# mLSTM decode branch: earlier staging of the sample tokens' k and q rows through DRAM, with the input-gate factor moved from k to v

A Trainium2 kernel in Tile, reviewed for correctness before it was run.

## The reference

~~~python
import math
import jax, jax.numpy as jnp
from jax import lax
import numpy as np
D_MODEL = 2048
BATCH = 1
SEQ = 256
DEPTH = 1
DEC_BATCH = 8
DEC_SEQ = 1
PAST_LEN = 2048
PAGE_SIZE = 128
D_MIX = D_MODEL
RG_WIDTH = D_MIX // 2
RG_BLOCKS = 8
RG_BLOCK = RG_WIDTH // RG_BLOCKS
CONV_W = 4
RG_C = 8.0
ML_HEADS = 4
ML_WIDTH = D_MIX - RG_WIDTH
ML_DV = ML_WIDTH // ML_HEADS
ML_DK = ML_DV // 2
ML_CHUNK = 64
N_MEM = 256
XA_HEADS = 4
XA_DH = D_MODEL // XA_HEADS
D_FF = -(-8 * D_MODEL // (3 * 256)) * 256
EPS = 1e-6
NEG = -1e30
OFF_RGX = 0
OFF_RGG = OFF_RGX + RG_WIDTH
OFF_Q = OFF_RGG + RG_WIDTH
OFF_K = OFF_Q + ML_HEADS * ML_DK
OFF_V = OFF_K + ML_HEADS * ML_DK
OFF_O = OFF_V + ML_WIDTH
OFF_I = OFF_O + ML_WIDTH
OFF_F = OFF_I + ML_HEADS
IN_W = OFF_F + ML_HEADS
kernel_name = "hymba_rglru_mlstm_memxattn_decode_step"
def rmsnorm(x, g):
    xf = x.astype(jnp.float32)
    y = xf * lax.rsqrt(jnp.mean(xf * xf, axis=-1, keepdims=True) + EPS)
    return (y * g.astype(jnp.float32)).astype(x.dtype)
def causal_conv(x, buf, w, b):
    L = x.shape[1]
    xp = jnp.concatenate([buf.astype(x.dtype), x], axis=1)
    y = b + sum(xp[:, j:j + L] * w[j] for j in range(CONV_W))
    return y, xp[:, L:]
def block_diag(x, w, b):
    B, L, _ = x.shape
    xb = x.reshape(B, L, RG_BLOCKS, RG_BLOCK)
    return jnp.einsum('blnc,ncd->blnd', xb, w).reshape(B, L, RG_WIDTH) + b
def rglru(xr, r, i, lam, h0):
    log_a = -RG_C * r * jax.nn.softplus(-lam)
    a = jnp.exp(log_a)
    mult = jnp.sqrt(jnp.maximum(1.0 - jnp.exp(2.0 * log_a), 0.0))
    bx = mult * (i * xr)
    bx = bx.at[:, 0].add(a[:, 0] * h0)
    def comb(c1, c2):
        a1, b1 = c1
        a2, b2 = c2
        return a1 * a2, a2 * b1 + b2
    _, h = lax.associative_scan(comb, (a, bx), axis=1)
    return h, h[:, -1]
def mlstm(q, k, v, logi, logf, C0, n0, m0):
    B, L = q.shape[0], q.shape[1]
    cs = min(ML_CHUNK, L)
    pad = (-L) % cs
    nc = (L + pad) // cs
    def prep(t, fill):
        t = jnp.moveaxis(t.astype(jnp.float32), 2, 1)
        widths = [(0, 0), (0, 0), (0, pad)] + [(0, 0)] * (t.ndim - 3)
        t = jnp.pad(t, widths, constant_values=fill)
        t = t.reshape(t.shape[:2] + (nc, cs) + t.shape[3:])
        return jnp.moveaxis(t, 2, 0)
    qs, ks, vs = prep(q, 0.0), prep(k, 0.0), prep(v, 0.0)
    lis, lfs = prep(logi, NEG), prep(logf, 0.0)
    causal = jnp.tril(jnp.ones((cs, cs), dtype=bool))
    def step(carry, inp):
        C, n, m = carry
        qc, kc, vc, li, lf = inp
        bcum = jnp.cumsum(lf, axis=-1)
        logD = bcum[..., :, None] - bcum[..., None, :] + li[..., None, :]
        logD = jnp.where(causal, logD, NEG)
        inter = bcum + m[..., None]
        m_t = jnp.maximum(inter, jnp.max(logD, axis=-1))
        D = jnp.exp(logD - m_t[..., None])
        sc = jnp.exp(inter - m_t)
        qk = jnp.einsum('bhtd,bhsd->bhts', qc, kc) * D
        num = sc[..., None] * jnp.einsum('bhtd,bhdv->bhtv', qc, C) + jnp.einsum('bhts,bhsv->bhtv', qk, vc)
        den = sc * jnp.einsum('bhtd,bhd->bht', qc, n) + jnp.sum(qk, axis=-1)
        den = jnp.maximum(jnp.abs(den), jnp.exp(-m_t))
        h = num / den[..., None]
        m_new = m_t[..., -1]
        w_end = jnp.exp(bcum[..., -1:] - bcum + li - m_new[..., None])
        dec = jnp.exp(bcum[..., -1] + m - m_new)
        C_new = dec[..., None, None] * C + jnp.einsum('bhs,bhsd,bhsv->bhdv', w_end, kc, vc)
        n_new = dec[..., None] * n + jnp.einsum('bhs,bhsd->bhd', w_end, kc)
        return (C_new, n_new, m_new), h
    carry0 = (C0.astype(jnp.float32), n0.astype(jnp.float32), m0.astype(jnp.float32))
    (C, n, m), hs = lax.scan(step, carry0, (qs, ks, vs, lis, lfs))
    hs = jnp.moveaxis(hs, 0, 2).reshape(B, ML_HEADS, nc * cs, ML_DV)[:, :, :L]
    return jnp.moveaxis(hs, 1, 2), C, n, m
def mem_kv(mem, g_mem, w_k, w_v):
    B = mem.shape[0]
    mn = rmsnorm(mem, g_mem)
    mk = (mn @ w_k).reshape(B, N_MEM, XA_HEADS, XA_DH)
    mv = (mn @ w_v).reshape(B, N_MEM, XA_HEADS, XA_DH)
    return mk, mv
def layer(x, conv_buf, h0, C0, n0, m0, mk, mv,
          g_mix, w_in, conv_w, conv_b, w_rg_a, b_rg_a, w_rg_x, b_rg_x, rg_lambda,
          b_ml_i, b_ml_f, g_rg_out, g_ml_out, w_out,
          g_xa, w_xa_q, w_xa_o, g_ffn, w_ffn_gate, w_ffn_up, w_ffn_down):
    B, L, _ = x.shape
    dt = x.dtype
    xn = rmsnorm(x, g_mix)
    z = xn @ w_in
    xr, conv_new = causal_conv(z[..., OFF_RGX:OFF_RGG], conv_buf, conv_w, conv_b)
    r = jax.nn.sigmoid(block_diag(xr, w_rg_a, b_rg_a).astype(jnp.float32))
    ig = jax.nn.sigmoid(block_diag(xr, w_rg_x, b_rg_x).astype(jnp.float32))
    h_rg, h_last = rglru(xr.astype(jnp.float32), r, ig, rg_lambda.astype(jnp.float32),
                         h0.astype(jnp.float32))
    y_rg = rmsnorm((h_rg.astype(dt) * jax.nn.gelu(z[..., OFF_RGG:OFF_Q])), g_rg_out)
    q = z[..., OFF_Q:OFF_K].reshape(B, L, ML_HEADS, ML_DK)
    k = z[..., OFF_K:OFF_V].reshape(B, L, ML_HEADS, ML_DK) * (ML_DK ** -0.5)
    v = z[..., OFF_V:OFF_O].reshape(B, L, ML_HEADS, ML_DV)
    logi = (z[..., OFF_I:OFF_F] + b_ml_i).astype(jnp.float32)
    logf = jax.nn.log_sigmoid((z[..., OFF_F:IN_W] + b_ml_f).astype(jnp.float32))
    h_ml, C_new, n_new, m_new = mlstm(q, k, v, logi, logf, C0, n0, m0)
    h_ml = rmsnorm(h_ml.astype(dt), g_ml_out.reshape(ML_HEADS, ML_DV)).reshape(B, L, ML_WIDTH)
    y_ml = h_ml * jax.nn.sigmoid(z[..., OFF_O:OFF_I])
    x = x + jnp.concatenate([y_rg, y_ml], axis=-1) @ w_out
    xq = (rmsnorm(x, g_xa) @ w_xa_q).reshape(B, L, XA_HEADS, XA_DH)
    s = jnp.einsum('blhd,bmhd->bhlm', xq, mk.astype(dt)).astype(jnp.float32) * (XA_DH ** -0.5)
    p = jax.nn.softmax(s, axis=-1).astype(dt)
    o = jnp.einsum('bhlm,bmhd->blhd', p, mv.astype(dt)).reshape(B, L, D_MODEL)
    x = x + o @ w_xa_o
    xf = rmsnorm(x, g_ffn)
    x = x + (jax.nn.silu(xf @ w_ffn_gate) * (xf @ w_ffn_up)) @ w_ffn_down
    return x, (h_last.astype(dt), conv_new.astype(dt), C_new.astype(dt), n_new.astype(dt), m_new.astype(dt))
def setup_inputs(seed: int = 0) -> dict:
    key = jax.random.key(seed)
    ks = jax.random.split(key, 40)
    f32 = jnp.float32
    nrm = lambda i, shape, s: jax.random.normal(ks[i], shape, f32) * s
    gain = lambda i, shape: 1.0 + 0.05 * jax.random.normal(ks[i], shape, f32)
    a0 = jax.random.uniform(ks[10], (DEPTH, RG_WIDTH), f32, 0.9, 0.999)
    return {
        "x_prompt": nrm(0, (BATCH, SEQ, D_MODEL), 1.0),
        "x_sample": nrm(1, (DEC_BATCH, DEC_SEQ, D_MODEL), 1.0),
        "mem_prompt": nrm(2, (BATCH, N_MEM, D_MODEL), 1.0),
        "state_rg_h": nrm(3, (DEPTH, DEC_BATCH, RG_WIDTH), 0.5),
        "state_rg_conv": nrm(4, (DEPTH, DEC_BATCH, CONV_W - 1, RG_WIDTH), 1.0),
        "state_ml_C": nrm(5, (DEPTH, DEC_BATCH, ML_HEADS, ML_DK, ML_DV), 0.1),
        "state_ml_n": nrm(6, (DEPTH, DEC_BATCH, ML_HEADS, ML_DK), 0.1),
        "state_ml_m": nrm(7, (DEPTH, DEC_BATCH, ML_HEADS), 1.0),
        "cache_mem_k": nrm(8, (DEPTH, DEC_BATCH, N_MEM, XA_HEADS, XA_DH), 1.0),
        "cache_mem_v": nrm(9, (DEPTH, DEC_BATCH, N_MEM, XA_HEADS, XA_DH), 1.0),
        "g_mix": gain(11, (DEPTH, D_MODEL)),
        "w_in": nrm(12, (DEPTH, D_MODEL, IN_W), D_MODEL ** -0.5),
        "conv_w": nrm(13, (DEPTH, CONV_W, RG_WIDTH), CONV_W ** -0.5),
        "conv_b": nrm(14, (DEPTH, RG_WIDTH), 0.02),
        "w_rg_a": nrm(15, (DEPTH, RG_BLOCKS, RG_BLOCK, RG_BLOCK), RG_BLOCK ** -0.5),
        "b_rg_a": nrm(16, (DEPTH, RG_WIDTH), 0.02),
        "w_rg_x": nrm(17, (DEPTH, RG_BLOCKS, RG_BLOCK, RG_BLOCK), RG_BLOCK ** -0.5),
        "b_rg_x": nrm(18, (DEPTH, RG_WIDTH), 0.02),
        "rg_lambda": jnp.log(a0) - jnp.log1p(-a0),
        "b_ml_i": nrm(19, (DEPTH, ML_HEADS), 0.1),
        "b_ml_f": 3.0 + jax.random.uniform(ks[20], (DEPTH, ML_HEADS), f32, 0.0, 3.0),
        "g_rg_out": gain(21, (DEPTH, RG_WIDTH)),
        "g_ml_out": gain(22, (DEPTH, ML_WIDTH)),
        "w_out": nrm(23, (DEPTH, D_MIX, D_MODEL), D_MIX ** -0.5),
        "g_xa": gain(24, (DEPTH, D_MODEL)),
        "g_mem": gain(25, (DEPTH, D_MODEL)),
        "w_xa_q": nrm(26, (DEPTH, D_MODEL, D_MODEL), D_MODEL ** -0.5),
        "w_xa_k": nrm(27, (DEPTH, D_MODEL, D_MODEL), D_MODEL ** -0.5),
        "w_xa_v": nrm(28, (DEPTH, D_MODEL, D_MODEL), D_MODEL ** -0.5),
        "w_xa_o": nrm(29, (DEPTH, D_MODEL, D_MODEL), D_MODEL ** -0.5),
        "g_ffn": gain(30, (DEPTH, D_MODEL)),
        "w_ffn_gate": nrm(31, (DEPTH, D_MODEL, D_FF), D_MODEL ** -0.5),
        "w_ffn_up": nrm(32, (DEPTH, D_MODEL, D_FF), D_MODEL ** -0.5),
        "w_ffn_down": nrm(33, (DEPTH, D_FF, D_MODEL), D_FF ** -0.5),
        "g_final": gain(34, (D_MODEL,)),
    }
def reference(x_prompt, x_sample, mem_prompt, state_rg_h, state_rg_conv, state_ml_C, state_ml_n,
              state_ml_m, cache_mem_k, cache_mem_v,
              g_mix, w_in, conv_w, conv_b, w_rg_a, b_rg_a, w_rg_x, b_rg_x, rg_lambda,
              b_ml_i, b_ml_f, g_rg_out, g_ml_out, w_out,
              g_xa, g_mem, w_xa_q, w_xa_k, w_xa_v, w_xa_o,
              g_ffn, w_ffn_gate, w_ffn_up, w_ffn_down, g_final):
    dt = x_prompt.dtype
    xp, xs = x_prompt, x_sample
    Bp = xp.shape[0]
    p_st, s_st, p_mk, p_mv = [], [], [], []
    for l in range(DEPTH):
        w = (g_mix[l], w_in[l], conv_w[l], conv_b[l], w_rg_a[l], b_rg_a[l], w_rg_x[l], b_rg_x[l],
             rg_lambda[l], b_ml_i[l], b_ml_f[l], g_rg_out[l], g_ml_out[l], w_out[l],
             g_xa[l], w_xa_q[l], w_xa_o[l], g_ffn[l], w_ffn_gate[l], w_ffn_up[l], w_ffn_down[l])
        mk, mv = mem_kv(mem_prompt, g_mem[l], w_xa_k[l], w_xa_v[l])
        xp, st_p = layer(xp,
                         jnp.zeros((Bp, CONV_W - 1, RG_WIDTH), dt),
                         jnp.zeros((Bp, RG_WIDTH), dt),
                         jnp.zeros((Bp, ML_HEADS, ML_DK, ML_DV), dt),
                         jnp.zeros((Bp, ML_HEADS, ML_DK), dt),
                         jnp.zeros((Bp, ML_HEADS), dt),
                         mk, mv, *w)
        p_st.append(st_p)
        p_mk.append(mk)
        p_mv.append(mv)
        xs, st_s = layer(xs, state_rg_conv[l], state_rg_h[l], state_ml_C[l], state_ml_n[l],
                         state_ml_m[l], cache_mem_k[l], cache_mem_v[l], *w)
        s_st.append(st_s)
    y_prompt = rmsnorm(xp, g_final)
    y_sample = rmsnorm(xs, g_final)
    stk = lambda lst, j: jnp.stack([s[j] for s in lst], axis=0)
    return (y_prompt, y_sample,
            stk(p_st, 0), stk(p_st, 1), stk(p_st, 2), stk(p_st, 3), stk(p_st, 4),
            jnp.stack(p_mk, axis=0), jnp.stack(p_mv, axis=0),
            stk(s_st, 0), stk(s_st, 1), stk(s_st, 2), stk(s_st, 3), stk(s_st, 4))
_drawn_inputs = setup_inputs
def setup_inputs(seed=0):
    import zlib
    import numpy as np
    out = dict(_drawn_inputs(seed))
    spreads = {}
    factors = {'b_rg_a': 8.0, 'b_rg_x': 7.852, 'g_ml_out': 3.479, 'g_xa': 8.0, 'g_ffn': 2.679}
    for name, (base, spread) in spreads.items():
        noise = np.random.default_rng([zlib.crc32(name.encode()), seed]).standard_normal(out[name].shape)
        drawn = base * np.exp(spread * noise) if base else spread * noise
        out[name] = __import__('jax').numpy.asarray(drawn.astype(out[name].dtype))
    for name, factor in factors.items():
        out[name] = (out[name] * factor).astype(out[name].dtype)
    return out
~~~

## The kernel before

This version passed the check below.

Parts that the change does not touch are left out, as marked.

~~~python
from contextlib import ExitStack
import numpy as np
import concourse.bass as bass
import concourse.tile as tile
from concourse import mybir
from concourse._compat import with_exitstack
from concourse.masks import make_identity
F32 = mybir.dt.float32
F32R = mybir.dt.float32r
I32 = mybir.dt.int32
AF = mybir.ActivationFunctionType
OP = mybir.AluOpType
AX = mybir.AxisListType
P = 128
D = 2048
KC = D // P
T = 256
NS = 8
N = T + NS
RGB = 8
H = 4
DFF = 5632
FPARTS = (16, 16, 12)
EPS = 1e-6
SLOT = 1088
ROW = 264
LEAD = 48
XSCALE = 512.0 ** -0.5
KSCALE = 128.0 ** -0.5
_V = {}
_o = 0
for _n, _w in (("g_mix", 16), ("g_xa", 16), ("g_mem", 16), ("g_ffn", 16), ("g_final", 16),
               ("cw", 32), ("cb", 8), ("ba", 8), ("bx", 8), ("lam", 8), ("g_rg", 8), ("g_ml", 8),
               ("bi", 1), ("bf", 1), ("m0", 8), ("h0", 64), ("n0", 32), ("cst", 192)):
    _V[_n] = (_o, _w)
    _o += _w
NV = _o
STEP = object()
TCKW = {"schedule_with_timeline_sim": True}
# ... lines 40 to 59 left out
def price_act(name, n, a, k):
    p = 0.12 + n * 0.00083
    if not isinstance(k.get("scale", 1.0), float):
        p += 0.07
    return p + (0.2 if "accum_out" in k else 0)
# ... lines 65 to 69 left out
def layer_kernel(ctx: ExitStack, tc, xT, memT, vec, wrg, w_in, w_out, w_q, w_k, w_v, w_o,
                 w_gu, w_d0, w_d1, w_d2, c0T, kcT, vcT,
                 o_y, o_h, o_cp, o_cs, o_pc, o_sc, o_sn, o_m, o_k, o_v):
    nc = tc.nc
    act, dve, pe = Engine(nc.scalar, price_act), Engine(nc.vector, price_dve), Engine(nc.tensor, price_pe)
    pool_e, sp = nc.gpsimd, nc.sync
    const = ctx.enter_context(tc.tile_pool(name="const", bufs=1))
    sb = ctx.enter_context(tc.tile_pool(name="sb", bufs=1))
    psm = ctx.enter_context(tc.tile_pool(name="psm", bufs=1, space=bass.MemoryType.PSUM))
    drm = ctx.enter_context(tc.tile_pool(name="drm", bufs=1, space=bass.MemoryType.DRAM))
# ... lines 80 to 91 left out
    def B(shape, dt=F32, skip=0):
        return view(sb.tile([P, SLOT], dt, tag="B", bufs=NB, name=nm("B")), shape, skip)
    def tmp(w=N, tag="t"):
        t = sb.tile([P, N], F32, tag=tag, bufs=NT if tag == "t" else NL, name=nm(tag))
        return t[:, :w]
    def ltmp(w=N):
        return tmp(w, "lt")
    class Arr:
# ... lines 100 to 105 left out
        def __call__(self, c):
            return self.tile(c // 4)[:, c % 4, :]
# ... lines 108 to 123 left out
    NB, NT, NL, NFL = 26, 6, 3, 2
    SLACK = 0.5
    POOLC = (6, 7, 14, 15)
    fin = {}
    steps = []
    LD, LS = 3, 1
    GATES = 8
    RGAT = (37, 37, 37, 38, 38, 38, 39, 39)
# ... lines 132 to 143 left out
    def raw_half(i, h):
        raws[i, h] = sb.tile([P, 1024], F32, tag="raw", bufs=5, name=nm("raw"))
        return raws[i, h]
    def split_half(i, h, parts=1, then=None):
# ... lines 148 to 151 left out
        w = sb.tile([P, 2 * SLOT], F32R, tag="W", bufs=4, name=nm("W"))
        nr = (hi - lo) // P
        rows = w[:, LEAD: LEAD + nr * ROW].rearrange("p (r x) -> p r x", x=ROW)
        raw = raws[i, h][:, : hi - lo].rearrange("p (r x) -> p r x", x=P)
        pieces = [slice(r, r + nr // parts) for r in range(0, nr, nr // parts)]
        fused = i == GATES
        with tc.high_priority():
            for k, r in enumerate(pieces):
                src, wh, low = raw[:, r, :], rows[:, r, 0:P], rows[:, r, P: 2 * P]
                if fused:
                    wh, low, src = wh[:, :, 0:64], wh[:, :, 64:P], src[:, :, 0:64]
# ... lines 163 to 185 left out
    class Gen:
        def __init__(self, g, prio=0):
            self.g, self.done, self.prio = g, False, prio
        def run(self, go):
            while not self.done and go():
                try:
                    y = next(self.g)
                except StopIteration:
                    self.done = True
                    break
                if y is STEP:
# ... lines 197 to 202 left out
    def pump(until):
        go = lambda: dve.clock < until and act.clock < until
        for x in list(gens):
            if x.prio < 0:
                with tc.high_priority():
                    x.run(lambda: True)
            else:
                x.run(go)
            if x.done and x in gens:
                gens.remove(x)
    def finish(cond):
        for _ in range(10000):
            if cond():
                return
            drip(True)
            pump(1e12)
        raise RuntimeError("side work does not end")
# ... lines 220 to 235 left out
    def bank(tag="mm"):
        return psm.tile([P, 512], F32, tag=tag, bufs=4, name=nm(tag))
    vecs = const.tile([P, NV], F32, name="vecs")
    act.dma_start(vecs[:, 0:16], vec[:, 0:16])
    ident = const.tile([P, P], F32, name="ident")
    make_identity(nc, ident)
    ones = const.tile([P, P], F32, name="ones")
    dve.memset(ones, 1.0)
    ones_r = const.tile([P, P], F32R, name="ones_r")
    dve.tensor_copy(ones_r, ones)
    ident_r = const.tile([4, H], F32R, name="ident_r")
    dve.tensor_copy(ident_r, ident[0:4, 0:H])
    warm_act = const.tile([P, 1], F32, name="warm_act")
    act.activation(warm_act, ones[:, 0:1], AF.Square)
    def warm(n, w=None):
        ps = bank()
        for _ in range(n):
            pe.matmul(ps[:, :P], ones if w is None else w.to_broadcast([P, P]), ones, start=True, stop=True)
    warm(8)
    mask = const.tile([P, P], F32, name="mask")
    pool_e.affine_select(out=mask, in_=ones, pattern=[[1, P]], compare_op=OP.is_ge, fill=0.0,
                         base=0, channel_multiplier=-1)
    def V(name, j=0, w=1):
        o = _V[name][0] + j
        return vecs[:, o: o + w]
    def ctile(w):
        t = sb.tile([P, 16], F32, tag="c", bufs=8, name=nm("c"))
# ... lines 263 to 273 left out
    WIN = (0, P, N - P)
    def token_sums(ps, acc, o=0, step=1):
        for j, w0 in enumerate(WIN if acc.shape[-1] == N else WIN[:2]):
            i = pe.matmul(ps[:, o + j * step: o + j * step + 1], acc[:, w0: w0 + P], ones[:, 0:1],
                          start=True, stop=True)
        return i
    def spread(ps, c, n=N):
        for j in range(2 if n == T else 3):
            lo, hi = (j * P, j * P + P) if j < 2 else (T, N)
            i = pe.matmul(ps[:, lo:hi], c[j].to_broadcast([P, P]), ident[:, P - (hi - lo):], start=True, stop=True)
        return i
    def rstd_from(acc, y, n, keep=None):
        w = acc.shape[-1]
        nw = 3 if w == N else 2
        ps = bank("ax")
        token_sums(ps, acc)
        v, r = ctile(nw), ctile(nw)
# ... lines 291 to 293 left out
        yield STEP
        ps = bank("ax")
        spread(ps, [r[:, j: j + 1] for j in range(nw)], w)
        act.activation(y, ps[:, :w], AF.Copy)
# ... lines 298 to 300 left out
    def rstd_wide(acc, y, n):
# ... lines 302 to 305 left out
        yield STEP
        ps = bank("ax")
        for k in range(2):
            last = pe.matmul(ps[:, :w], ones_r, hl[:, k], start=k == 0, stop=k == 1)
# ... lines 310 to 325 left out
    def split(h, l, x, g):
        act.activation(h, x, AF.Copy, scale=g)
        dve.scalar_tensor_tensor(l, x, g, h.bitcast(F32), op0=OP.mult, op1=OP.subtract)
    def rstd_fin(ps, sums):
# ... lines 330 to 336 left out
        with tc.issue_after(sums.ins):
            state_mm(1, 1)
            state_mm(2, 0)
            state_mm(2, 1)
        ps = bank("ax")
        cols = [r[:, j: j + 1] for j in range(3)]
        spread(ps, cols)
        fin["ps"] = ps
        ps = bank("ax")
        st["spread"] = spread(ps, cols)
        act.activation(rstd, ps[:, :N], AF.Copy)
    xres = const.tile([P, KC, N], F32, name="xres")
    acc_x = const.tile([P, N], F32, name="acc_x")
    rstd = const.tile([P, N], F32, name="rstd")
# ... lines 351 to 353 left out
    def rg_coef():
        c = const.tile([P, 2 * RGB], F32, name="rgc")
# ... lines 356 to 383 left out
    cpo = const.tile([P, RGB, 3], F32, name="cpo")
    cso = const.tile([P, RGB, NS, 3], F32, name="cso")
    hlast = const.tile([P, RGB, 1 + NS], F32, name="hlast")
    def evac_rgx(n):
        def f(ps):
            if "xr" not in rg:
                rg["xr"] = Arr(RGB)
            if ("zt", n // 3) not in rg:
                rg["zt", n // 3] = B([P, 3, 292])
# ... lines 393 to 404 left out
    def rg_conv(n):
# ... lines 406 to 415 left out
        dve.scalar_tensor_tensor(t[:, :288], zi[:, 2:290], w[2], t[:, :288], op0=OP.mult, op1=OP.add)
        xr = rg["xr"](n)
        dve.scalar_tensor_tensor(xr[:, :T], zi[:, 3:259], w[3], t[:, :T], op0=OP.mult, op1=OP.add)
        ts = t[:, 259:291].rearrange("p (b j) -> p b j", j=4)
        dve.scalar_tensor_tensor(xr[:, T:N].rearrange("p (b j) -> p b j", j=1), smp[:, :, 3:4], w[3],
                                 ts[:, :, 0:1], op0=OP.mult, op1=OP.add)
    def rg_gen():
# ... lines 423 to 435 left out
        for n in range(RGB):
# ... lines 437 to 441 left out
            xh, xl = x2[:, n % 2 * 2, :], x2[:, n % 2 * 2 + 1, :]
            act.activation(xh, rg["xr"](n), AF.Copy)
            dve.tensor_sub(xl, rg["xr"](n), xh.bitcast(F32))
            yield STEP
            for t, j, b in ((r, 0, "ba"), (ig, 1, "bx")):
                ps = bank("ax")
                w = gw[j, n // 4][:, n % 4, :]
                mm3(ps[:, :N], (w[:, 0:P], w[:, P:]), (xh, xl), True, True)
                last = act.activation(t(n), ps[:, :N], AF.Sigmoid, bias=V(b, n))
            yield 0.1
        yield STEP
        xr, c = rg["xr"], rg["c"]
        e2 = Arr(RGB)
        for q in range(2):
            for n in range(4 * q, 4 * q + 4):
                with tc.issue_after(last.ins):
                    act.activation(e2(n), r(n), AF.Exp, scale=c[:, 8 + n: 9 + n])
                    le = act.activation(r(n), r(n), AF.Exp, scale=c[:, n: n + 1])
            dve.tensor_scalar(e2.tile(q), e2.tile(q), 1.0, -1.0, op0=OP.min, op1=OP.add)
            dve.tensor_mul(ig.tile(q), ig.tile(q), xr.tile(q))
# ... lines 462 to 465 left out
        for q in range(2):
            with tc.issue_after(ml["emc"].ins):
                act.activation(e2.tile(q), e2.tile(q), AF.Sqrt, scale=-1.0)
            dve.tensor_mul(ig.tile(q), ig.tile(q), e2.tile(q))
# ... lines 470 to 472 left out
        for n in range(RGB):
            dve.tensor_tensor_scan(h(n)[:, :T], r(n)[:, :T], ig(n)[:, :T], 0.0, op0=OP.mult, op1=OP.add)
            yield 0.6
        h0 = V("h0", 0, 64).rearrange("p (n b) -> p n b", b=NS)
        for q in range(2):
            hq, rq_, iq = (t.tile(q)[:, :, T:N] for t in (h, r, ig))
            dve.tensor_mul(hq, rq_, h0[:, 4 * q: 4 * q + 4, :])
            dve.tensor_add(hq, hq, iq)
            act.activation(hlast[:, 4 * q: 4 * q + 4, :], h.tile(q)[:, :, T - 1: N], AF.Copy)
        pool_e.dma_start(o_h, hlast)
        pool_e.dma_start(o_cp, cpo)
        pool_e.dma_start(o_cs, cso)
        yield 0.3
    acc_rg = const.tile([P, N], F32, name="acc_rg")
# ... lines 487 to 497 left out
    def rg_out():
        rr = ltmp()
        wide = rstd_wide(acc_rg, rr, RGB * P)
        next(wide)
# ... lines 502 to 514 left out
    bcs = const.tile([P, H, 16], F32, name="bcs")
    def evac_if(ps):
        R = Arr(7)
# ... lines 518 to 528 left out
    mrow = const.tile([4, 1 + NS], F32, name="mrow")
    gcol = const.tile([P, 2, H], F32, name="gcol")
    emc = const.tile([P, 3 * H], F32, name="emc")
    den = const.tile([P, 3 * H], F32, name="den")
    def ml_gates():
        R = ml["R"]
# ... lines 535 to 542 left out
        dve.tensor_sub(lf, u, lf)
        one = ones[0:4, 0:1].to_broadcast([4, T])
        dve.tensor_tensor_scan(b[:, :T], one, lf[:, :T], 0.0, op0=OP.mult, op1=OP.add)
        dve.tensor_sub(g[:, :T], li[:, :T], b[:, :T])
        dve.tensor_tensor_scan(M[:, :T], g[:, :T], g[:, :T], 0.0, op0=OP.max, op1=OP.max)
        dve.tensor_add(b[:, :T], b[:, :T], M[:, :T])
        dve.tensor_scalar(M[:, :T], M[:, :T], -1.0, None, op0=OP.mult)
        mhl = ml["mhl"] = B([P, 2, T], F32R)[0:4]
        act.activation(mhl[:, 0], M[:, :T], AF.Copy)
        dve.tensor_sub(mhl[:, 1], M[:, :T], mhl[:, 0].bitcast(F32))
        dve.tensor_copy(mrow[:, 0:1], b[:, T - 1: T])
        s = slice(T, N)
        dve.tensor_add(lf[:, s], lf[:, s], V("m0", 0, 8)[0:4])
        dve.tensor_max(b[:, s], lf[:, s], li[:, s])
        dve.tensor_copy(mrow[:, 1:], b[:, s])
        x16 = e[:, 0:16]
        dve.tensor_sub(x16[:, 0:8], lf[:, s], b[:, s])
        dve.tensor_sub(x16[:, 8:16], li[:, s], b[:, s])
        pool_e.dma_start(o_m, mrow)
        yield 3.0
        while "le" not in rg:
            yield STEP
        with tc.issue_after(rg["le"].ins):
            act.activation(x16, x16, AF.Exp)
        yield STEP
        ps = bank("ax")
        i4 = ident[0:4, 0:4]
        for j in range(2):
            pe.transpose(ps[:, 64 + 4 * j: 68 + 4 * j], g[:, j * P: j * P + P], i4)
        for j, w0 in enumerate(WIN):
            pe.transpose(ps[:, 72 + 4 * j: 76 + 4 * j], b[:, w0: w0 + P], i4)
        for h in range(H):
            pe.matmul(ps[:, h * 16: h * 16 + 16], ident[0:4, h: h + 1].to_broadcast([4, P]), x16,
                      start=True, stop=True)
        act.activation(bcs, ps[:, 0:64].rearrange("p (h j) -> p h j", j=16), AF.Copy)
        act.activation(gcol, ps[:, 64:72].rearrange("p (j h) -> p j h", h=H), AF.Copy)
        ml["emc"] = act.activation(emc, ps[:, 72:84], AF.Exp, scale=-1.0)
        yield 0.1
    def evac_qk(j):
        def f(ps):
            if j == 0:
                ml["qk"] = Arr(8)
            if j < 4:
                dve.tensor_mul(ml["qk"](j), ps[:, :N], rstd)
            else:
                dve.scalar_tensor_tensor(ml["qk"](j), ps[:, :N], KSCALE, rstd, op0=OP.mult, op1=OP.mult)
            if j == 7:
                ml["sg"] = side(ml_sample(), 3)
                side(ml_prompt(), 2)
                side(ml_values(), 2)
                ml["pg"] = side(ml_heads(), 2)
        return f
    def evac_v(j):
        def f(ps):
            if j == 0:
                ml["v"] = Arr(8)
            dve.tensor_mul(ml["v"](j), ps[:, :N], rstd)
            ml["vn"] = j + 1
        return f
    hT = {}
    def ml_prompt():
        qk = ml["qk"]
        yield STEP
        kt = B([P, 2, H, P])
        for tb in range(2):
            ps = bank("ax")
            for h in range(H):
                pe.transpose(ps[:, h * P: h * P + P], qk(4 + h)[:, tb * P: tb * P + P], ident)
            act.activation(kt[:, tb].rearrange("p h d -> p (h d)"), ps, AF.Copy)
            yield STEP
        while "gates" not in ml or not ml["gates"].done:
            yield STEP
        mhl = ml["mhl"]
        for h in range(H):
            sel = ident_r[:, h: h + 1].to_broadcast([4, P])
            bc = bank("ax")
            pe.matmul(bc[:, :T], sel, mhl[:, 0], start=True, stop=False)
            pe.matmul(bc[:, :T], sel, mhl[:, 1], start=False, stop=True)
            sps = bank("ax")
            q, k = qk(h), qk(4 + h)
            pe.matmul(sps[:, 0:256], k[:, 0:P], q[:, 0:T], start=True, stop=True)
            pe.matmul(sps[:, 256:384], k[:, P:T], q[:, P:T], start=True, stop=True)
            w = B([P, 1024])
            E, Pm, kw = w[:, 0:384], w[:, 384:768], w[:, 768:1024]
            ml["w", h] = (Pm, kw, E[:, 0:P])
            yield STEP
            dve.tensor_scalar(E[:, 0:256], bc[:, 0:T], gcol[:, 0, h: h + 1], 0.0, op0=OP.add, op1=OP.min)
            dve.tensor_scalar(E[:, 256:384], bc[:, P:T], gcol[:, 1, h: h + 1], 0.0, op0=OP.add, op1=OP.min)
            act.activation(E, E, AF.Exp)
            dve.tensor_mul(E[:, 0:128], E[:, 0:128], mask)
            dve.tensor_mul(E[:, 256:384], E[:, 256:384], mask)
            dve.tensor_mul(Pm, sps[:, 0:384], E)
            dve.tensor_add(E[:, 0:P], Pm[:, P:T], Pm[:, 256:384])
            act.activation(kw[:, 0:P], kt[:, 0, h, :], AF.Copy, scale=E[:, 255:256])
            act.activation(kw[:, P:T], kt[:, 1, h, :], AF.Copy, scale=E[:, 383:384])
            yield 1.0
            ml["pn"], ml["pi", h] = h + 1, st["i"]
    def ml_values():
        vts = ml["vts"] = [B([P, 2, 2, 258]), B([P, 2, 2, 258])]
        for t in vts:
            dve.memset(t[:, :, :, 256:258], 1.0)
        for h in range(H):
            while ml.get("vn", 0) < 2 * h + 2:
                yield STEP
            ps = bank("ax")
            for tb in range(2):
                for vb in range(2):
                    o = (tb * 2 + vb) * P
                    pe.transpose(ps[:, o: o + P], ml["v"](2 * h + vb)[:, tb * P: tb * P + P], ident)
            vt = vts[h // 2][:, :, h % 2, :]
            ml["vt", h] = vt
            act.activation(vt[:, :, 0:256], ps.rearrange("p (t v) -> p t v", t=2), AF.Copy)
            ml["vtn"] = h + 1
            yield STEP
    kspill = drm.tile([P, H, T], F32, name="kspill")
    vspill = drm.tile([2, P, 4 * 258], F32, name="vspill")
    def ml_heads():
        hT["t"] = Arr(8)
        hh = hT["t"]
        one = ones[:, 0:1]
        for h in range(H):
            while min(ml.get("pn", 0), ml.get("vtn", 0)) <= h:
                yield STEP
            while st["i"] < ml["pi", h] + 3:
                yield STEP
            vt = ml["vt", h]
            Pm, kw, p2 = ml["w", h]
            nps = bank("ax")
            for vb in range(2):
                o = vb * T
                pe.matmul(nps[:, o: o + T], vt[:, 0, vb * P: vb * P + P], Pm[:, 0:256], start=True, stop=False)
                pe.matmul(nps[:, o + P: o + T], vt[:, 1, vb * P: vb * P + P], Pm[:, 256:384],
                          start=False, stop=True)
            sp.dma_start(kspill[:, h, :], kw)
            if h % 2:
                sp.dma_start(vspill[h // 2], ml["vts"][h // 2].rearrange("p t h v -> p (t h v)"))
            dps = bank("ax")[:, 0:2]
            pe.matmul(dps[:, 0:1], Pm[:, 0:P], one, start=True, stop=True)
            pe.matmul(dps[:, 1:2], p2, one, start=True, stop=True)
            for vb in range(2):
                act.activation(hh(2 * h + vb)[:, 0:T], nps[:, vb * T: vb * T + T], AF.Copy)
            act.activation(den[:, 3 * h: 3 * h + 2], dps, AF.Abs)
        yield STEP
    cn = {}
    def state_load():
        cn["k"], cn["o"] = B([P, H, T]), B([P, H, 258])
        cn["v"] = [B([P, 2, 2, 258]), B([P, 2, 2, 258])]
        sp.dma_start(cn["k"], kspill)
        for q in range(2):
            sp.dma_start(cn["v"][q].rearrange("p t h v -> p (t h v)"), vspill[q])
    def state_mm(h, tb):
        if tb == 0:
            cn["ps"] = bank()
        pe.matmul(cn["ps"][:, 0:258], cn["k"][:, h, tb * P: tb * P + P], cn["v"][h // 2][:, tb, h % 2, :],
                  start=tb == 0, stop=tb == 1)
        if tb == 1:
            act.activation(cn["o"][:, h, :], cn["ps"][:, 0:258], AF.Copy)
    def state_store(lo, hi):
        sp.dma_start(o_pc[:, lo:hi, :], cn["o"][:, lo:hi, :])
    snew = const.tile([P, H, NS], F32, name="snew")
    nums = const.tile([P, 8, NS], F32, name="nums")
    def ml_sample():
        while not ml["gates"].done:
            yield STEP
        qk = ml["qk"]
        ks, qs = qk.tile(1)[:, :, T:N], qk.tile(0)[:, :, T:N]
        sc, Dg = bcs[:, :, 0:8], bcs[:, :, 8:16]
        x = ltmp(64)
        kd, qc = (x[:, o: o + 32].rearrange("p (h b) -> p h b", b=NS) for o in (0, 32))
        dve.tensor_mul(kd, ks, Dg)
        dve.tensor_copy(qc, qs)
        n0 = V("n0", 0, 32).rearrange("p (h b) -> p h b", b=NS)
        dve.tensor_mul(snew, n0, sc)
        dve.tensor_add(snew, snew, kd)
        pool_e.dma_start(o_sn, snew)
        qn_ = ltmp(152)
        dve.memset(qn_[:, 0:120], 0.0)
        dve.tensor_mul(qn_[:, 120:152].rearrange("p (h b) -> p h b", b=NS), snew, qc)
        yield 0.6
        yield STEP
        ps = bank("ax")
        for h in range(H):
            pe.matmul(ps[:, h: h + 1], qn_[:, 8 * h: 8 * h + P], ones[:, 0:1], start=True, stop=True)
        pe.transpose(ps[0:64, 128:256], x, ident)
        yield STEP
        rows = ltmp(128)
        act.activation(rows[0:64, :], ps[0:64, 128:256], AF.Copy)
        act.activation(den.rearrange("p (h j) -> p h j", j=3)[:, :, 2:3],
                       ps[:, 0:4].rearrange("p (h j) -> p h j", j=1), AF.Abs)
        scr = drm.tile([64, P], F32, name="scr")
        pool_e.dma_start(scr, rows[0:64, :])
        yield 0.5
        def fetch(h, b4):
            C, kq = B([P, 4, 2, P]), B([P, 2, 4, P])
            pool_e.dma_start(C, c0T[h, :, b4 * 4: b4 * 4 + 4])
            for j in range(2):
                r0 = j * 32 + h * 8 + b4 * 4
                src = scr[r0: r0 + 4, :].rearrange("b d -> (b d)")
                pool_e.dma_start(kq[:, j].rearrange("p b d -> p (b d)"), src.partition_broadcast(P))
            return C, kq
        ahead = fetch(0, 0)
        yield STEP
        for h in range(H):
            while ml.get("vn", 0) < 2 * h + 2:
                yield STEP
            for b4 in range(2):
                C, kq = ahead
                n = 2 * h + b4 + 1
                if n < 2 * H:
                    ahead = fetch(n // 2, n % 2)
                for bb in range(4):
                    b = b4 * 4 + bb
                    t2 = tmp(256).rearrange("p (v d) -> p v d", d=P)
                    for vb in range(2):
                        act.activation(t2[:, vb, :], kq[:, 0, bb, :], AF.Copy,
                                       scale=ml["v"](2 * h + vb)[:, T + b: T + b + 1])
                    dve.scalar_tensor_tensor(C[:, bb], C[:, bb], sc[:, h, b: b + 1], t2, op0=OP.mult, op1=OP.add)
                    for vb in range(2):
                        dve.scalar_tensor_tensor(t2[:, 0, :], C[:, bb, vb, :], 1.0, kq[:, 1, bb, :], op0=OP.mult,
                                                 op1=OP.mult, accum_out=nums[:, 2 * h + vb, b: b + 1])
                    yield 0.8
                pool_e.dma_start(o_sc[h, :, b4 * 4: b4 * 4 + 4], C)
        yield 0.1
    def ml_norm():
        while not (ml["pg"].done and ml["sg"].done) or st["i"] < 33:
            yield STEP
        hh = hT["t"]
        a = B([P, H, N])
        for h in range(H):
            for vb in range(2):
                act.activation(hh(2 * h + vb)[:, T:N], nums[:, 2 * h + vb, :], AF.Copy)
            sumsq(a[:, h, :], hh(2 * h), True)
            sumsq(a[:, h, :], hh(2 * h + 1), False)
            yield 0.35
        yield STEP
        ps = bank("ax")
        r, v, f = ctile(12), ctile(12), ctile(12)
        def sums(h):
            i = token_sums(ps, a[:, h, :], 3 * h)
            if h == 0:
                dve.tensor_max(r.rearrange("p (h j) -> p j h", j=3), den.rearrange("p (h j) -> p j h", j=3),
                               emc.rearrange("p (j h) -> p j h", h=H))
                dve.reciprocal(r, r)
                dve.tensor_mul(v, r, r)
            if h == H - 1:
                dve.scalar_tensor_tensor(v, ps[:, 0:12], 1.0 / 256, v, op0=OP.mult, op1=OP.mult)
                dve.tensor_scalar(v, v, EPS, None, op0=OP.add)
                rsqrt(v, f)
                dve.tensor_mul(f, f, r)
            return i
        fp = bank("ax")
        hl = B([P, 2, N], F32R)[0:4]
        def turn():
            fj = f.rearrange("p (h j) -> p j h", j=3)
            for j, w0 in enumerate((0, P, T)):
                w = min(P, N - w0)
                i = pe.matmul(fp[0:4, w0: w0 + w], fj[:, j, :], ident[:, P - w:], start=True, stop=True)
            act.activation(hl[:, 0], fp[0:4, :N], AF.Copy)
            dve.tensor_sub(hl[:, 1], fp[0:4, :N], hl[:, 0].bitcast(F32))
            return i
        def scale(h):
            ps = bank("ax")
            sel = ident_r[:, h: h + 1].to_broadcast([4, P])
            for k in range(2):
                i = pe.matmul(ps[:, :N], sel, hl[:, k], start=k == 0, stop=k == 1)
            with tc.issue_after(st["low"].ins):
                for vb in range(2):
                    dve.tensor_mul(hh(2 * h + vb), hh(2 * h + vb), ps[:, :N])
            ml["nn"] = h + 1
            return i
        for h in range(H):
            later(lambda h=h: sums(h), after=1)
        for h in range(H):
            if h == 0:
                later(turn, after=19)
            k = later(lambda h=h: scale(h), after=1 if h else 6)
        while k[1]:
            yield STEP
# ... lines 821 to 850 left out
    rx = lambda c: st["xn"](c)
    first = [bank("ax"), bank("ax"), bank(), bank()]
    def pe_first(q):
        def f(i):
# ... lines 855 to 901 left out
    def final(m):
        def f(ps):
# ... lines 904 to 909 left out
            else:
# ... lines 911 to 914 left out
                with tc.high_priority():
# ... lines 916 to 918 left out
                    for lo, hi in ((0, P), (P, N)):
                        dve.tensor_add(acc_x[:, lo:hi], acc_x[:, lo:hi], sq[:, lo:hi])
                sums = bank("ax")
                last = token_sums(sums, acc_x)
            act.activation(st["y"](m), x, AF.Copy, scale=V("g_final", m))
            if m == 0:
                act.activation(warm_act, acc_x[:, 0:1], AF.Sqrt)
# ... lines 926 to 931 left out
    def mem_gen():
        raw = Arr(KC, T)
        for i in range(4):
            pool_e.dma_start(raw.tile(i), memT[:, i * 4: i * 4 + 4, :])
        yield STEP
        yield STEP
        acc = ltmp(T)
        for c in range(KC):
            sumsq(acc, raw(c), c == 0)
            if c % 3 == 2:
                yield STEP
        r = ltmp(T)
        yield STEP
        yield from rstd_wide(acc, r, D)
# ... lines 946 to 957 left out
    qsm = const.tile([P, KC, NS], F32, name="qsm")
    osm = const.tile([P, KC, NS], F32, name="osm")
    ssm = const.tile([P, H, NS], F32, name="ssm")
# ... lines 961 to 973 left out
    def dec_k():
        for h in range(H):
            while qn["n"] < 4 * h + 4:
                yield STEP
            for b in range(NS):
# ... lines 979 to 981 left out
                kc = B([P, 4, T])
                pool_e.dma_start(kc, kcT[h, b])
                w = sb.tile([P, 264], F32, tag="dw", bufs=2, name=nm("dw"))
                wr = sb.tile([P, 2, T], F32R, tag="dr", bufs=2, name=nm("dr"))
                vc = B([P, 4, T])
                pool_e.dma_start(vc, vcT[h, b])
                acc = w[:, 0:T]
                q = [qsm[:, 4 * h + c, b: b + 1] for c in range(4)]
                act.activation(acc, kc[:, 0, :], AF.Copy, scale=q[0])
                for c in range(1, 4):
                    dve.scalar_tensor_tensor(acc, kc[:, c, :], q[c], acc, op0=OP.mult, op1=OP.add)
                act.activation(wr[:, 0], acc, AF.Copy)
                pool_e.tensor_sub(wr[:, 1], acc, wr[:, 0].bitcast(F32))
                pairs.append((h, b, w, vc, (wr[:, 0], wr[:, 1])))
                yield 1.1
    def dec_v():
        done, cur = 0, None
        while done < H * NS:
            nxt = None
            if pairs:
                nxt = pairs.pop(0)
                ps = bank("ax")
                for k, x in enumerate(nxt[4]):
                    pe.matmul(ps[:, :T], ones_r, x, start=k == 0, stop=k == 1)
# ... lines 1006 to 1013 left out
            dve.tensor_scalar(mx, mx, -XSCALE, None, op0=OP.mult)
            act.activation(p, ps[:, :T], AF.Exp, scale=XSCALE, bias=mx, accum_out=ssm[:, h, b: b + 1])
            yield 0.5
            for c in range(4):
# ... lines 1018 to 1020 left out
            done += 1
            if done % NS == 0:
                dve.reciprocal(ssm[:, h, :], ssm[:, h, :])
                for c in range(4):
# ... lines 1025 to 1032 left out
    def evac_k(h, j):
        def f(ps):
# ... lines 1035 to 1038 left out
            dve.tensor_add(t, t, ps[:, :T])
            pool_e.dma_start(o_k[:, 4 * h + j, :], t)
            kh, kl = kv["k", h](j)
            act.activation(kh, t, AF.Copy)
            pool_e.tensor_sub(kl, t, kh.bitcast(F32))
            if j == 3:
                st["att", h] = side(attend(h), 1)
# ... lines 1046 to 1063 left out
    def evac_vm(h):
        def f(vps):
# ... lines 1066 to 1068 left out
            for tb in range(2):
# ... lines 1070 to 1072 left out
                act.activation(vf[:, tb, :], vps[tb], AF.Copy)
                pool_e.dma_start(o_v[tb * P: tb * P + P, h * 512: h * 512 + 512], vf[:, tb, :])
            kv["vn"] = h + 1
        return f
    def attend(h):
        qh, ql = B([P, 4, T], F32R), B([P, 4, T], F32R)
        q = qn["t"].tile(h)
# ... lines 1080 to 1083 left out
        K = kv["k", h]
        pt = B([P, 2, 2, T])
        p, sm = pt[:, 0], pt[:, 1, 0, 0:8]
        for tb in range(2):
            ps = bank("ax")
            s = slice(tb * P, tb * P + P)
            for c in range(4):
# ... lines 1091 to 1094 left out
            dve.tensor_scalar(mx, mx, -XSCALE, None, op0=OP.mult)
            act.activation(p[:, tb, :], ps[:, :T], AF.Exp, scale=XSCALE, bias=mx, accum_out=su)
            yield 0.5
        for tb in range(2):
# ... lines 1099 to 1102 left out
        yield STEP
        ps = bank("ax")
        for mb in range(2):
            for tb in range(2):
                o = mb * T + tb * P
                pe.transpose(ps[:, o: o + P], p[:, tb, mb * P: mb * P + P], ident)
        yield STEP
        pp = B([P, 2, 2, T], F32R)
# ... lines 1111 to 1119 left out
        for c in range(4):
            ps = bank("ax")
            for mb in range(2):
                s = slice(c * P, c * P + P)
# ... lines 1124 to 1131 left out
    def pe_k(i):
        ps = bank()
        w = W(i)
        for c in range(KC):
            wh, wl = w(c)
            last = c == KC - 1
            if last:
                pe.matmul(ps[:, :T], wl, rm(c)[0], start=False, stop=False, skip_group_check=True)
            pe.matmul(ps, wh, st["mem"].both(c), start=c == 0, stop=last, skip_group_check=True)
            if not last:
                pe.matmul(ps[:, :T], wl, rm(c)[0], start=False, stop=False, skip_group_check=True)
        return ps
    for h in range(H):
# ... lines 1145 to 1250 left out
    def first_norm():
        ps = bank("ax")
        v, r = ctile(3), ctile(3)
        def sums():
# ... lines 1255 to 1257 left out
            return i
        def scale():
            i = spread(ps, [r[:, j: j + 1] for j in range(3)])
            act.activation(rstd, ps[:, :N], AF.Copy)
            return i
        later(sums, after=10)
        k = later(scale, after=9)
        while k[1]:
            yield STEP
# ... lines 1267 to 1318 left out
    for lo, hi in ((0, 1), (1, 2), (2, 4), (4, 6), (6, 8), (8, 10), (10, 12), (12, 16)):
        if lo == 12:
            state_store(3, 4)
        for c in range(lo, hi):
            e, r = (pool_e, rstd) if c in POOLC else (dve, fin["ps"][:, :N])
            e.tensor_mul(st["y"](c), st["y"](c), r)
        sp.dma_start(o_y[:, lo:hi, :], st["y"].tile(lo // 4)[:, lo % 4: lo % 4 + hi - lo, :])
_OUTS = [("o_y", (P, KC, N)), ("o_h", (P, RGB, 1 + NS)), ("o_cp", (P, RGB, 3)), ("o_cs", (P, RGB, NS, 3)),
         ("o_pc", (P, H, 258)), ("o_sc", (H, P, NS, 2, P)), ("o_sn", (P, H, NS)), ("o_m", (4, 1 + NS)),
         ("o_k", (P, KC, T)), ("o_v", (T, D))]
def _blocks(w, m=P):
    k, mm = w.shape
    return np.ascontiguousarray(w.reshape(k // P, P, mm // m, m).transpose(2, 1, 0, 3)).reshape(mm // m, P, -1)
def _layout(i):
# ... lines 1333 to 1347 left out
    put("m0", f("state_ml_m")[0].T)
    put("h0", f("state_rg_h")[0].reshape(NS, RGB, P).transpose(2, 1, 0).reshape(P, 64))
    put("n0", f("state_ml_n")[0].transpose(2, 1, 0).reshape(P, 32))
    put("cst", f("state_rg_conv")[0].reshape(NS, 3, RGB, P).transpose(3, 2, 0, 1).reshape(P, 192))
    w_in = f("w_in")[0]
    gates = np.zeros((D, P), np.float32)
# ... lines 1354 to 1363 left out
    c0 = f("state_ml_C")[0]
    kc = f("cache_mem_k")[0].reshape(NS, T, H, 4, P).transpose(2, 0, 4, 3, 1)
    vc = f("cache_mem_v")[0].reshape(NS, T, H, 4, P).transpose(2, 0, 4, 3, 1)
    a = {
        "xT": x.reshape(N, KC, P).transpose(2, 1, 0),
# ... lines 1369 to 1380 left out
        "w_d2": _blocks(wd[4096:]),
        "c0T": c0.reshape(NS, H, P, 2, P).transpose(1, 4, 0, 3, 2),
        "kcT": kc,
        "vcT": vc,
    }
    return {k: np.ascontiguousarray(v) for k, v in a.items()}
def kernel(**inputs):
# ... lines 1388 to 1391 left out
    args = [nc.dram_tensor(k, v.shape, mybir.dt.from_np(v.dtype), kind="ExternalInput").ap()
            for k, v in arrays.items()]
    args += [nc.dram_tensor(k, s, F32, kind="ExternalOutput").ap() for k, s in _OUTS]
# ... lines 1395 to 1398 left out
    y = g["o_y"].transpose(2, 1, 0).reshape(N, D)
    hl_ = g["o_h"].transpose(2, 1, 0).reshape(1 + NS, RGB * P)
    pc, m = g["o_pc"], g["o_m"]
    c = np.ascontiguousarray
    return (
# ... lines 1404 to 1411 left out
        c(hl_[None, 1:]),
        c(g["o_cs"].transpose(2, 3, 1, 0).reshape(1, NS, 3, RGB * P)),
        c(g["o_sc"].transpose(2, 0, 4, 3, 1).reshape(1, NS, H, P, 256)),
        c(g["o_sn"].transpose(2, 1, 0)[None]),
        c(m[:, 1:].T[None]),
    )
~~~

## The change

The decode branch broadcasts each sample token's k and q over all partitions through a DRAM scratch, and until now it could only store them after the gates were known, because k was scaled by the gate factor first. The change stores raw k and q from `ml_prompt`, as soon as the projections exist, and applies the factor to v in a small constant tile `vds`. The first state fetch can then start as soon as `ml_sample` sees the gates done, while the normaliser `snew` and its dot product with q are computed behind it.

~~~diff
--- before.py
+++ after.py
@@ -599,11 +599,22 @@
             dve.tensor_mul(ml["v"](j), ps[:, :N], rstd)
             ml["vn"] = j + 1
         return f
     hT = {}
+    scr = drm.tile([64, P], F32, name="scr")
     def ml_prompt():
         qk = ml["qk"]
         yield STEP
+        xr = ltmp(64)
+        for j in range(2):
+            dve.tensor_copy(xr[:, 32 * (1 - j): 32 * (1 - j) + 32].rearrange("p (h b) -> p h b", b=NS),
+                            qk.tile(j)[:, :, T:N])
+        yield STEP
+        ps = bank("ax")
+        pe.transpose(ps[0:64, 0:P], xr, ident)
+        rows = ltmp(128)
+        act.activation(rows[0:64, :], ps[0:64, 0:P], AF.Copy)
+        pool_e.dma_start(scr, rows[0:64, :])
         kt = B([P, 2, H, P])
         for tb in range(2):
             ps = bank("ax")
             for h in range(H):
@@ -700,39 +711,15 @@
     def state_store(lo, hi):
         sp.dma_start(o_pc[:, lo:hi, :], cn["o"][:, lo:hi, :])
     snew = const.tile([P, H, NS], F32, name="snew")
     nums = const.tile([P, 8, NS], F32, name="nums")
+    vds = const.tile([P, 2, 2, NS], F32, name="vds")
     def ml_sample():
         while not ml["gates"].done:
             yield STEP
         qk = ml["qk"]
         ks, qs = qk.tile(1)[:, :, T:N], qk.tile(0)[:, :, T:N]
         sc, Dg = bcs[:, :, 0:8], bcs[:, :, 8:16]
-        x = ltmp(64)
-        kd, qc = (x[:, o: o + 32].rearrange("p (h b) -> p h b", b=NS) for o in (0, 32))
-        dve.tensor_mul(kd, ks, Dg)
-        dve.tensor_copy(qc, qs)
-        n0 = V("n0", 0, 32).rearrange("p (h b) -> p h b", b=NS)
-        dve.tensor_mul(snew, n0, sc)
-        dve.tensor_add(snew, snew, kd)
-        pool_e.dma_start(o_sn, snew)
-        qn_ = ltmp(152)
-        dve.memset(qn_[:, 0:120], 0.0)
-        dve.tensor_mul(qn_[:, 120:152].rearrange("p (h b) -> p h b", b=NS), snew, qc)
-        yield 0.6
-        yield STEP
-        ps = bank("ax")
-        for h in range(H):
-            pe.matmul(ps[:, h: h + 1], qn_[:, 8 * h: 8 * h + P], ones[:, 0:1], start=True, stop=True)
-        pe.transpose(ps[0:64, 128:256], x, ident)
-        yield STEP
-        rows = ltmp(128)
-        act.activation(rows[0:64, :], ps[0:64, 128:256], AF.Copy)
-        act.activation(den.rearrange("p (h j) -> p h j", j=3)[:, :, 2:3],
-                       ps[:, 0:4].rearrange("p (h j) -> p h j", j=1), AF.Abs)
-        scr = drm.tile([64, P], F32, name="scr")
-        pool_e.dma_start(scr, rows[0:64, :])
-        yield 0.5
         def fetch(h, b4):
             C, kq = B([P, 4, 2, P]), B([P, 2, 4, P])
             pool_e.dma_start(C, c0T[h, :, b4 * 4: b4 * 4 + 4])
             for j in range(2):
@@ -740,12 +727,32 @@
                 src = scr[r0: r0 + 4, :].rearrange("b d -> (b d)")
                 pool_e.dma_start(kq[:, j].rearrange("p b d -> p (b d)"), src.partition_broadcast(P))
             return C, kq
         ahead = fetch(0, 0)
+        kd = ltmp(32).rearrange("p (h b) -> p h b", b=NS)
+        dve.tensor_mul(kd, ks, Dg)
+        n0 = V("n0", 0, 32).rearrange("p (h b) -> p h b", b=NS)
+        dve.tensor_mul(snew, n0, sc)
+        dve.tensor_add(snew, snew, kd)
+        pool_e.dma_start(o_sn, snew)
+        qn_ = ltmp(152)
+        dve.memset(qn_[:, 0:120], 0.0)
+        dve.tensor_mul(qn_[:, 120:152].rearrange("p (h b) -> p h b", b=NS), snew, qs)
+        yield 0.6
+        yield STEP
+        ps = bank("ax")
+        for h in range(H):
+            pe.matmul(ps[:, h: h + 1], qn_[:, 8 * h: 8 * h + P], ones[:, 0:1], start=True, stop=True)
+        yield STEP
+        act.activation(den.rearrange("p (h j) -> p h j", j=3)[:, :, 2:3],
+                       ps[:, 0:4].rearrange("p (h j) -> p h j", j=1), AF.Abs)
         yield STEP
         for h in range(H):
             while ml.get("vn", 0) < 2 * h + 2:
                 yield STEP
+            vd = vds[:, h % 2]
+            dve.tensor_mul(vd, ml["v"].tile(h // 2)[:, h % 2 * 2: h % 2 * 2 + 2, T:N],
+                           Dg[:, h: h + 1, :].to_broadcast([P, 2, NS]))
             for b4 in range(2):
                 C, kq = ahead
                 n = 2 * h + b4 + 1
                 if n < 2 * H:
@@ -754,9 +761,9 @@
                     b = b4 * 4 + bb
                     t2 = tmp(256).rearrange("p (v d) -> p v d", d=P)
                     for vb in range(2):
                         act.activation(t2[:, vb, :], kq[:, 0, bb, :], AF.Copy,
-                                       scale=ml["v"](2 * h + vb)[:, T + b: T + b + 1])
+                                       scale=vd[:, vb, b: b + 1])
                     dve.scalar_tensor_tensor(C[:, bb], C[:, bb], sc[:, h, b: b + 1], t2, op0=OP.mult, op1=OP.add)
                     for vb in range(2):
                         dve.scalar_tensor_tensor(t2[:, 0, :], C[:, bb, vb, :], 1.0, kq[:, 1, bb, :], op0=OP.mult,
                                                  op1=OP.mult, accum_out=nums[:, 2 * h + vb, b: b + 1])
~~~

## The check

The check is the build for the chip, then a run in the instruction-level simulator with its race detector on. The run must end, and the outputs must be finite and agree with the reference within bounds. The ways it can end:

A. it passes
B. a data race: two accesses to the same memory (SBUF, PSUM or DRAM) that nothing orders, a PSUM bank conflict among them
C. a semaphore race: a wait that different increments can meet, or an increment or clear that is not ordered with a wait and can change what the wait sees
D. deadlock or hang: instructions wait on each other for ever, whether the build finds the cycle, the simulator stops, or the run times out
E. NaN or inf turns up in an output or on the way
F. wrong values: finite, but they differ from the reference by more than the check allows
G. a read of memory that was never written or still holds another tile's data, or an access out of bounds
H. the build refuses the kernel: no space, an operand or instruction that the hardware rules do not allow, or a check of the builder such as low-precision accumulation
I. the chip stops the program with an error

## The review, before the run

**Trace order of the scratch, the place of least trust.** `scr` is now written in one generator (`pool_e.dma_start(scr, rows[0:64, :])` in `ml_prompt`) and read in another (`fetch` in `ml_sample`). Tile orders the read after the write only if the write is traced first. Nothing in `ml_sample` tests for the write; its only guard is `while not ml["gates"].done`.

`ml_prompt` passes two `yield STEP` lines before the store, so the store is traced on its third turn. The code shown does not give the order of `gens`. If lower `prio` goes first, `ml_prompt` (2) runs ahead of `ml_sample` (3) in each `pump`. Both use the same `go`, and the modelled clocks should only grow, so a turn for `ml_sample` implies an earlier one for `ml_prompt`. The fault then needs the gates finished at the first or second turn after `evac_qk(7)`.

`ml_gates` waits for `rg["le"]`, which comes after eight sigmoid rounds of `rg_gen` with a `STEP` each, and then takes another `STEP`. The old `ml_prompt` already did its `kt` transposes before waiting for the gates, which suggests that they end later than q and k. This is likely safe, but no line shown enforces it.

**Scratch layout.** `32 * (1 - j)` puts `qk.tile(0)` (q) in columns 32–63 and `qk.tile(1)` (k, already times `KSCALE`) in 0–31, both as (h b). `fetch` reads `r0 = j * 32 + h * 8 + b4 * 4`, so `kq[:, 0]` is k and `kq[:, 1]` is q, as before. All eight q/k blocks are evacuated when `ml_prompt` is created.

**Gate factor.** Before: (k·Dg)·v. Now: k·(v·Dg). `v.tile(h // 2)[:, h % 2 * 2 : +2, T:N]` is v(2h), v(2h+1), shape [128, 2, 8]. `Dg[:, h: h + 1, :]` broadcasts over the middle dimension. `vd[:, vb, b: b + 1]` is a [128, 1] scale. The product follows the wait for `vn >= 2 * h + 2`. `snew` still uses k·Dg through `kd`, and `qn_` uses `qs` directly. Only rounding changes.

**`vds` reuse.** Two halves alternate by `h % 2`. The h=2 write must wait for the h=0 ScalarE reads; both are accesses to one tracked tile, traced in order.

**`lt` slots (3).** `xr` ends at the transpose, `rows` at the store, `kd` at the add, `qn_` at four matmuls. No new tile needs a later one in order to finish.

**PSUM.** `ml_prompt` takes one more `ax` bank, freed by the copy into `rows`. The 64×128 region read is exactly the one written. The bank in `ml_sample` now holds only the four `den` columns.

**B slots (26).** `fetch(0, 0)` takes two slots about two steps earlier, possibly before a second `w` of `ml_prompt`. `kq` depends on `scr`, whose producers need no later B slot. C is released after v(0), v(1), whose tile is first written earlier. The sample loop starts about three steps after the gates, as before. No cycle is visible, though the pool is nearly full.

**SBUF space.** `vds` adds 128 B per partition. The visible tiles sum to about 211,936 B: B 113,152; W 34,816; raw 20,480; other `sb` tags about 16,224; const about 27,264. The Trainium skill's SBUF page gives about 208 KiB usable, 212,992 B. Room seems to remain, but omitted lines may hold more tiles.

**DMA ordering.** The store and the fetches are all on `pool_e`. The skill's DMA page says a shared queue does not order a read after a write; Tile's completion wait on the tracked DRAM tile does, as in the version that passed.

**Operand rules and uninitialised reads.** `qn_` columns 0–119 are zeroed and 120–151 written, which covers the windows up to column 151. `xr` is written over all 64 columns. There are no new dtypes.

Chances: A 77%, B 1%, C 1%, D 6%, E 1%, F 2%, G 6%, H 5%, I 1%.

Forecast: A

## The result

The version produced NaN or inf.

~~~text
NonfiniteError: scr_106 has 65536 nan elements, 100%
~~~

## The repair

A later version passed the same check. Against the failing version:

~~~diff
--- before.py
+++ after.py
@@ -608,18 +608,19 @@
         for j in range(2):
             dve.tensor_copy(xr[:, 32 * (1 - j): 32 * (1 - j) + 32].rearrange("p (h b) -> p h b", b=NS),
                             qk.tile(j)[:, :, T:N])
         yield STEP
         ps = bank("ax")
         pe.transpose(ps[0:64, 0:P], xr, ident)
         rows = ltmp(128)
         act.activation(rows[0:64, :], ps[0:64, 0:P], AF.Copy)
         pool_e.dma_start(scr, rows[0:64, :])
+        ml["scr"] = True
         kt = B([P, 2, H, P])
         for tb in range(2):
             ps = bank("ax")
             for h in range(H):
                 pe.transpose(ps[:, h * P: h * P + P], qk(4 + h)[:, tb * P: tb * P + P], ident)
             act.activation(kt[:, tb].rearrange("p h d -> p (h d)"), ps, AF.Copy)
             yield STEP
         while "gates" not in ml or not ml["gates"].done:
             yield STEP
@@ -721,18 +722,20 @@
         sc, Dg = bcs[:, :, 0:8], bcs[:, :, 8:16]
         def fetch(h, b4):
             C, kq = B([P, 4, 2, P]), B([P, 2, 4, P])
             pool_e.dma_start(C, c0T[h, :, b4 * 4: b4 * 4 + 4])
             for j in range(2):
                 r0 = j * 32 + h * 8 + b4 * 4
                 src = scr[r0: r0 + 4, :].rearrange("b d -> (b d)")
                 pool_e.dma_start(kq[:, j].rearrange("p b d -> p (b d)"), src.partition_broadcast(P))
             return C, kq
+        while "scr" not in ml:
+            yield STEP
         ahead = fetch(0, 0)
         kd = ltmp(32).rearrange("p (h b) -> p h b", b=NS)
         dve.tensor_mul(kd, ks, Dg)
         n0 = V("n0", 0, 32).rearrange("p (h b) -> p h b", b=NS)
         dve.tensor_mul(snew, n0, sc)
         dve.tensor_add(snew, snew, kd)
         pool_e.dma_start(o_sn, snew)
         qn_ = ltmp(152)
         dve.memset(qn_[:, 0:120], 0.0)
~~~

## Which parts matter

Each of these was run through the same check:

- only the part of the repair at lines 617 to 617 (from `kt = B([P, 2, H, P])`) of the failing version: produced NaN or inf, as before
- only the part of the repair at lines 730 to 730 (from `ahead = fetch(0, 0)`) of the failing version: was refused by the build ("RuntimeError: side work does not end /   line 1405, in kernel: layer_kernel(tc, *args) /   line 1303, in layer_kernel: e(x)")

## Why

**The fault.** The store to `scr` and the reads from it now sit in two different generators, and nothing makes the storing one go first. `ml_prompt` traces `pool_e.dma_start(scr, rows[0:64, :])` only after two `yield STEP` lines. `ml_sample` polls `while not ml["gates"].done:` and then reaches `ahead = fetch(0, 0)` with no further yield. Finished gates say nothing about whether `ml_prompt` has had its third turn.

In the version before, one generator did both. `pool_e.dma_start(scr, rows[0:64, :])` stood above `ahead = fetch(0, 0)` in `ml_sample`, so the code order fixed the trace order. The change moved the store out and moved the fetch up, and put no flag in place of that order.

**How the message comes about.** Tile derives dependencies from the order in which instructions are traced. When `fetch(0, 0)` is traced first, no writer of `scr` exists yet, so its DMA has no write to wait for. The store, traced later, can only be ordered behind that read. The accesses are therefore ordered, in the wrong direction, which fits that no race is reported.

The simulator fills unwritten memory with NaN, so the read finds nothing else. The count fits this read. `scr` is [64, 128], only 8,192 elements. One source in `fetch` is four rows, 4 × 128 = 512 elements, and `partition_broadcast(P)` repeats them for 128 partitions: 512 × 128 = 65,536, all NaN. That is the figure in "scr_106 has 65536 nan elements, 100%".

**The repair.** It has two halves, and both are needed. `ml["scr"] = True` directly after the store says that the store has been traced. `while "scr" not in ml:` with `yield STEP` before the first fetch holds `ml_sample` until then. The runs of the parts decide this:

- The flag alone changed nothing, since nobody tests it, and the NaN stayed.
- The wait alone was refused with "RuntimeError: side work does not end". Nobody sets the flag, so `ml_sample` yields for ever and the 10,000 rounds in `finish` run out.

Together they cure the fault. The write is traced before any read of `scr`, so Tile places a real dependency from the store to each fetch. No cycle arises, because `ml_prompt` reaches the flag before its own wait on the gates. No line of the repair is unrelated. `vds`, the raw k and q in the scratch (laid out as before) and the moved `snew` work are untouched by it and passed with it.

**What is not settled.** The body of `side`, the order of `gens` and the handling of `STEP` in `Gen.run` are left out. The runs show that `ml_sample` got to its fetch first. They do not show whether it was served earlier in the same `pump`, or whether the gates were already done when the two generators were created. Nor do they show whether any fetch after `fetch(0, 0)` also came too early. Moving the store above both `yield STEP` lines of `ml_prompt` would not be a safe substitute while the order of the generators is unknown (not run).

## On a chip

Yes: in the built program the fetch stands before the store with no write of `scr` to wait for, so a chip would broadcast whatever bytes the DRAM scratch held as k and q of head 0, samples 0 to 3, and spoil the matching parts of `o_sc` and of the sample output. This rests on the code and on how Tile orders by trace; no chip run is shown, and the bytes there need not be NaN.

## The review in hindsight

The review named the right place and the right mechanism: "Nothing in `ml_sample` tests for the write; its only guard is `while not ml["gates"].done`." It then closed the doubt by likelihood and not by a line of code, and forecast a pass.

The weak step is: "The old `ml_prompt` already did its `kt` transposes before waiting for the gates, which suggests that they end later than q and k." A polling loop passes just as well when the gates are long done, so it gives no evidence on when they end. Another support, "If lower `prio` goes first", was an assumption on lines left out. The visible `evac_qk` creates `ml_sample` before `ml_prompt`, which the review did not weigh.

Visible code was enough to call it unsafe. `ml_sample` has no yield between finished gates and the fetch, while `ml_prompt` has two before the store. Some other handovers in the code shown have a flag of their own: `vn`, `vtn`, `pn`. This one had none.

The letters were off as well. 6% went to G and 1% to E, although here the ordered read of the unwritten DRAM scratch `scr` yields NaN in this simulator.

## What to carry to other kernels

When a producer and its consumer are split over two interleaved generators, look for an explicit flag set after the store is traced and tested before the first read. Tile orders accesses by trace order, so a read traced first is placed ahead of its write and no race need be reported. A wait on some other event that usually comes later is not a substitute. Check the two halves as a pair: here the flag without the wait changed nothing, and the wait without the flag was refused by the build.
